# A change to a kernel

A Trainium2 kernel in raw Bass. Each change is traced through the code before it is run; then its result is given, and at the end why.

## The inputs

From the reference program:

~~~python
D_MODEL = 1024
BATCH = 1
SEQ = 512
DEPTH = 1
HEAD_DIM = 64
N_MOBA_HEADS = 6
N_FOX_HEADS = 6
CONV_CH = 256
MOBA_W = N_MOBA_HEADS * HEAD_DIM
FOX_W = N_FOX_HEADS * HEAD_DIM
MIX_W = MOBA_W + FOX_W + CONV_CH
SPLIT_SIZES = [MOBA_W, MOBA_W, MOBA_W, FOX_W, FOX_W, FOX_W, N_FOX_HEADS, CONV_CH, CONV_CH, CONV_CH]
IN_W = int(sum(SPLIT_SIZES))
SPLIT_IDX = [int(v) for v in np.cumsum(SPLIT_SIZES)[:-1]]
MOBA_BLOCK = 256
MOBA_TOPK = 3
MOBA_Q_CHUNK = 32
FOX_Q_BLOCK = 128
CONV_WIDTH = 3
REL_BUCKETS = 32
REL_MAX_DIST = 128
D_FF = -(-8 * D_MODEL // (3 * 256)) * 256
RMS_EPS = 1e-6
kernel_name = "hybrid_moba_fox_shortconv_block"
_drawn_inputs = setup_inputs
def setup_inputs(seed: int = 0) -> dict:
    key = jax.random.key(seed)
    ks = jax.random.split(key, 14)
    f32 = jnp.float32
    nrm = lambda k, shape, s: (jax.random.normal(k, shape, f32) * s).astype(f32)
    return {
        "x": nrm(ks[0], (BATCH, SEQ, D_MODEL), 1.0),
        "w_in": nrm(ks[1], (DEPTH, D_MODEL, IN_W), D_MODEL ** -0.5),
        "b_f": 2.0 + nrm(ks[2], (DEPTH, N_FOX_HEADS), 0.1),
        "conv_w": nrm(ks[3], (DEPTH, CONV_WIDTH, CONV_CH), CONV_WIDTH ** -0.5),
        "w_out": nrm(ks[4], (DEPTH, MIX_W, D_MODEL), MIX_W ** -0.5),
        "rel_bias": nrm(ks[5], (REL_BUCKETS, N_MOBA_HEADS), 0.5),
        "g_pre_mix": 1.0 + nrm(ks[6], (DEPTH, D_MODEL), 0.05),
        "g_post_mix": 1.0 + nrm(ks[7], (DEPTH, D_MODEL), 0.05),
        "g_pre_ffn": 1.0 + nrm(ks[8], (DEPTH, D_MODEL), 0.05),
        "g_post_ffn": 1.0 + nrm(ks[9], (DEPTH, D_MODEL), 0.05),
        "w_gate": nrm(ks[10], (DEPTH, D_MODEL, D_FF), D_MODEL ** -0.5),
        "w_up": nrm(ks[11], (DEPTH, D_MODEL, D_FF), D_MODEL ** -0.5),
        "w_down": nrm(ks[12], (DEPTH, D_FF, D_MODEL), D_FF ** -0.5),
    }
def setup_inputs(seed=0):
    import zlib
    import numpy as np
    out = dict(_drawn_inputs(seed))
    spreads = {}
    factors = {'b_f': 18.787}
    for name, (base, spread) in spreads.items():
        noise = np.random.default_rng([zlib.crc32(name.encode()), seed]).standard_normal(out[name].shape)
        drawn = base * np.exp(spread * noise) if base else spread * noise
        out[name] = __import__('jax').numpy.asarray(drawn.astype(out[name].dtype))
    for name, factor in factors.items():
        out[name] = (out[name] * factor).astype(out[name].dtype)
    return out
~~~

## The kernel

This version passes the check below. Parts that the changes do not touch are left out, as marked.

~~~python
from contextlib import ExitStack
import concourse.bass as bass
from concourse import mybir
ALU = mybir.AluOpType
ACT = mybir.ActivationFunctionType
F32 = mybir.dt.float32
F32R = mybir.dt.float32r
BF16 = mybir.dt.bfloat16
P = 128
SEQ = 512
D = 1024
TT = SEQ // P
KT = D // P
DH = 64
N_MOBA = 6
N_FOX = 6
PAIRS = (N_MOBA + N_FOX) // 2
MOBA_PAIRS = N_MOBA // 2
CONV_CH = 256
D_FF = 2816
FT = D_FF // P
MOBA_W = N_MOBA * DH
FOX_W = N_FOX * DH
EPS = 1e-6
SCALE = DH ** -0.5
MASKED = -1.0e30
BUCKETS = 32
REL = 640
U_WOUT = 24
U_GU = U_WOUT + KT
U_DOWN = U_GU + 2 * FT
WOUT_ORDER = [6, 0, 1, 2, 3, 4, 7, 5]
RAW = 4
LOOP_DOWN = 16
LAST = FT - LOOP_DOWN
PROJ = (0, 1)
SBANK = (2, 3)
TBANK = (4, 5)
OBANK = 6
VTBANK = 7
MIX_BANKS = (2, 0, 2, 0)
GU_BANKS = ((6, 7), (2, 3))
DOWN_BANKS = (0, 4, 6, 2)
STEPS = 8 * PAIRS
def group(p, j):
    return j if p == 0 else 4 + 3 * (p - 1) + j
F_GROUP = 3
CONV_GROUP = group(PAIRS, 0)
GROUPS = CONV_GROUP + 6
def unit_group(u):
    return group(u // 3, u % 3)
def has_hi(G):
    return G != F_GROUP and G < CONV_GROUP and (G if G < 3 else G - 4) % 3 != 2
def finished(g):
    if g < 0:
        return []
    p, s = divmod(g, 8)
    if p < PAIRS - 1:
        return [group(p + 1, j) for j in range(3) if (8 * j + 7) // 3 == s]
    if p == PAIRS - 1:
        return [CONV_GROUP + m for m in range(6) if (8 * m + 7) // 6 == s]
    return []
def splits_at(g):
    if g < 0:
        return []
    p, s = divmod(g, 8)
    if p < PAIRS - 1:
        ahead = {0: 3 * (p + 1) + 1, 3: 3 * (p + 1) + 2, 5: 3 * (p + 2)}
        if p == PAIRS - 2:
            ahead[7] = 3 * PAIRS + 1
    else:
        ahead = dict(zip((0, 1, 2, 3, 5, 6, 7, 8), range(3 * PAIRS + 2, U_WOUT + 4)))
        s = g - 8 * (PAIRS - 1)
    return [ahead[s]] if s in ahead else []
def hybrid_block(nc, x, w_in_units, w_f, b_f, conv_w, w_out, rel_bias, bucket_onehot, g_pre_mix, g_post_mix,
                 g_pre_ffn, g_post_ffn, w_gate_units, w_up_units, w_down, out):
    rel_rows = nc.dram_tensor("rel_rows", (N_MOBA, REL), F32, kind="Internal")
    cum_rows = nc.dram_tensor("cum_rows", (N_FOX, SEQ), F32, kind="Internal")
    with ExitStack() as ctx:
        def sem(name):
            return ctx.enter_context(nc.semaphore(name))
        base = (nc.sbuf_base + 63) // 64 * 64
        KB = 1024
        def at(name, offset, shape, dt=F32):
            return nc.alloc_sbuf_tensor_at(name, shape, dt, offset=base + offset)
# ... lines 86 to 114 left out
        q_hl, q_lh, k_hl = [None] * 2, [None] * 2, [None] * 2
# ... lines 116 to 146 left out
        g_mix_c = at("g_mix_c", o, [P, KT]); o += 32
        conv_w_c = at("conv_w_c", o, [P, 2, 3]); o += 32
        wf_raw = at("wf_raw", o, [P, KT, N_FOX]); o += 192
        wf_hi = at("wf_hi", o, [P, KT, N_FOX], F32R); o += 192
        wf_lo = at("wf_lo", o, [P, KT, N_FOX], F32R); o += 192
        eps = at("eps", o, [P, 1]); o += 32
        bf_c = at("bf_c", o, [N_FOX, 1]); o += 32
        relb = at("relb", o, [BUCKETS, N_MOBA]); o += 32
        sumsq = at("sumsq", o, [P, 4, TT]); o += 64
        std = at("std", o, [P, 4, TT]); o += 64
        rstd = at("rstd", o, [P, 4, TT]); o += 64
        neg_max = at("neg_max", o, [P, STEPS]); o += 192
        row_sum = at("row_sum", o, [P, STEPS]); o += 192
        row_inv = at("row_inv", o, [P, STEPS]); o += 192
        assert base + o <= nc.sbuf_usable_end, (base + o, nc.sbuf_usable_end)
        onehot = at("onehot", a + 62 * KB, [BUCKETS, REL])
        rel_row = at("rel_row", a + 65 * KB, [N_MOBA, REL])
        f_z = at("f_z", a + 16 * KB, [N_FOX, SEQ])
        f_abs = at("f_abs", a + 8 * KB, [N_FOX, SEQ])
        f_log = at("f_log", a + 10 * KB, [N_FOX, SEQ])
        f_one = at("f_one", a + 12 * KB, [N_FOX, SEQ])
        f_cum = at("f_cum", 74 * KB, [N_FOX, SEQ])
        bank = ctx.enter_context(nc.psum_tensor("bank", [P, 8, SEQ], F32))
        x_in = [sem(f"x_in{t}") for t in range(TT)]
        tables_in = sem("tables_in")
        small_in = sem("small_in")
        raw_in = [sem(f"raw_in{n}") for n in range(RAW)]
        bias_in = [sem(f"bias_in{n}") for n in range(2)]
        rel_out = sem("rel_out")
        cum_out = sem("cum_out")
        g_mix_in = sem("g_mix_in")
        g_ffn_in = sem("g_ffn_in")
        out_done = sem("out_done")
        consts_done = sem("consts_done")
        rel_done = sem("rel_done")
        rel_copied = sem("rel_copied")
        sq_done = sem("sq_done")
        std_done = sem("std_done")
# ... lines 185 to 191 left out
        wf_hi_done = sem("wf_hi_done")
        wf_lo_done = sem("wf_lo_done")
        proj_done = sem("proj_done")
        proj_hi = sem("proj_hi")
        proj_read = sem("proj_read")
# ... lines 197 to 200 left out
        f_z_done = sem("f_z_done")
        f_log_done = sem("f_log_done")
        f_cum_done = sem("f_cum_done")
        s_done = sem("s_done")
# ... lines 205 to 236 left out
        def norm_no(n, t):
            return {SQ1: t + 1, SQ2: TT + 2 * t + 1, SQ3: TT + 2 * t + 2, SQ4: 3 * TT + t + 1}[n]
# ... lines 239 to 248 left out
        def _(sp):
            def load(u, src, free_value=None):
                if free_value is not None:
                    sp.wait_ge(lo_done, free_value)
                sp.dma_start(raw[u % RAW][:, :, :], src).then_inc(raw_in[u % RAW], 16)
            def unit(w, n):
                return w[n].rearrange("p (k n) -> p k n", n=P)
            def rows(w, k):
                return w[P * k:P * (k + 1), :].rearrange("p (k n) -> p k n", n=P)
            for t in range(TT):
                sp.dma_start(x_sb[:, t, :], x[P * t:P * (t + 1), :]).then_inc(x_in[t], 16)
            for u in range(U_WOUT):
                load(u, unit(w_in_units, u), u - RAW + 1 if u >= RAW else None)
            for n, k in enumerate(WOUT_ORDER):
                load(U_WOUT + n, rows(w_out, k), U_WOUT + n - RAW + 1)
            with sp.Fori(0, FT // 2) as i:
                for j in range(4):
                    w = (w_gate_units, w_up_units)[j % 2]
                    load(U_GU + j, w[bass.ds(i * 2 + j // 2, 1)].rearrange("o p (k n) -> (o p) k n", n=P),
                         i * 4 + (U_GU + j - RAW + 1))
            with sp.Fori(0, LOOP_DOWN // 4) as i:
                for j in range(4):
                    load(U_DOWN + j, w_down[bass.ds(i * (4 * P) + P * j, P), :].rearrange("p (k n) -> p k n", n=P),
                         i * 4 + (U_DOWN + j - RAW + 1))
            for f in range(LOOP_DOWN, FT):
                load(U_DOWN + f, rows(w_down, f), U_DOWN + f - RAW + 1)
            for t in range(TT):
                sp.wait_ge(y_done, t + 1)
                sp.dma_start(out[P * t:P * (t + 1), :], ff_y[:, t, :]).then_inc(out_done, 16)
            sp.wait_ge(out_done, 16 * TT)
        @block.gpsimd
        def _(pool):
            nc.gpsimd.memset(ident[:, :], 1.0).then_inc(consts_done, 1)
            nc.gpsimd.memset(ident_b[:, :], 1.0).then_inc(consts_done, 1)
            nc.gpsimd.memset(mask_b[:, :], 0.0).then_inc(consts_done, 1)
            nc.gpsimd.memset(eps[:, :], EPS).then_inc(consts_done, 1)
            pool.wait_ge(consts_done, 3)
            for m in (ident, ident_b):
                nc.gpsimd.affine_select(out=m[:, :], in_=m[:, :], compare_op=ALU.is_equal, fill=0.0, base=0,
                                        pattern=[[-1, P]], channel_multiplier=1).then_inc(consts_done, 1)
            nc.gpsimd.affine_select(out=mask_b[:, :], in_=mask_b[:, :], compare_op=ALU.is_ge, fill=MASKED, base=0,
                                    pattern=[[-1, P]], channel_multiplier=1).then_inc(consts_done, 1)
            nc.gpsimd.memset(f_one[:, :], 1.0).then_inc(consts_done, 1)
            pool.wait_ge(sq_done, TT)
            for m in (v_hi[0], v_lo[0], v_hi[1], v_lo[1]):
                nc.gpsimd.memset(m[:, :, 1, :].bitcast(F32), 0.0).then_inc(consts_done, 1)
            pool.wait_ge(rel_copied, 2)
            pool.dma_start(rel_rows.ap(), rel_row[:, :]).then_inc(rel_out, 16)
            for p in range(PAIRS):
                s = p % 2
                if p == 0:
                    pool.wait_ge(rel_out, 16)
                if p == MOBA_PAIRS:
                    pool.wait_ge(cum_out, 16)
                if p >= 2:
                    pool.wait_ge(biased, 8 * (p - 1))
                for h in range(2):
                    if p < MOBA_PAIRS:
                        src = bass.AP(rel_rows, (2 * p + h) * REL, [[1, P], [1, SEQ]])
                    else:
                        src = bass.AP(cum_rows, (2 * (p - MOBA_PAIRS) + h) * SEQ, [[0, P], [1, SEQ]])
                    pool.dma_start(bias[:, s, h, :], src).then_inc(bias_in[s], 16)
                pool.wait_ge(proj_read, group(p, 0) + 1)
                if p == 0:
                    pool.wait_ge(consts_done, 11)
                for n in range(4):
                    h, to = divmod(n, 2)
                    if 4 * p + n:
                        pool.wait_ge(swapped, 4 * p + n)
                    nc.gpsimd.tensor_copy(q_lh[s][DH * to:DH * (to + 1), h, :],
                                          q_hl[s][DH - DH * to:P - DH * to, h, :]).then_inc(swapped, 1)
                if p == 0:
                    pool.wait_ge(f_cum_done, 1)
                    pool.dma_start(cum_rows.ap(), f_cum[:, :]).then_inc(cum_out, 16)
            pool.wait_ge(pv_done, 2 * PAIRS)
            pool.wait_ge(biased, STEPS)
            pool.dma_start(g_post_mix_b[:, :], g_post_mix.partition_broadcast(P)).then_inc(g_mix_in, 16)
            pool.dma_start(g_pre_ffn_b[:, :], g_pre_ffn.partition_broadcast(P)).then_inc(g_mix_in, 16)
            pool.wait_ge(sq_done, 3 * TT)
            pool.dma_start(g_post_ffn_b[:, :], g_post_ffn.partition_broadcast(P)).then_inc(g_ffn_in, 16)
        @block.scalar
        def _(act_e):
            def split(u, value=None):
                hi, _ = split_slot(u)
                v = u if value is None else value
                act_e.wait_ge(raw_in[u % RAW], 16 * (v // RAW + 1) if value is None else value)
                nc.scalar.copy(hi[:, :, :], raw[u % RAW][:, :, :]).then_inc(hi_done, 1)
            def sum_squares(n, t, src, junk):
                nc.scalar.activation(junk, src, ACT.Square, accum_out=sumsq[:, n, t:t + 1]).then_inc(sq_done, 1)
                act_e.wait_ge(sq_done, norm_no(n, t))
                nc.scalar.activation(std[:, n, t:t + 1], sumsq[:, n, t:t + 1], ACT.Sqrt, bias=eps[:, :],
                                     scale=1.0 / D).then_inc(std_done, 1)
            act_e.dma_start(relb[:, :], rel_bias).then_inc(tables_in, 16)
            act_e.dma_start(onehot[:, :], bucket_onehot).then_inc(tables_in, 16)
            act_e.dma_start(g_mix_c[:, :], g_pre_mix).then_inc(small_in, 16)
            act_e.dma_start(bf_c[:, :], b_f).then_inc(small_in, 16)
            act_e.dma_start(conv_w_c[:, :, :], conv_w).then_inc(small_in, 16)
            act_e.dma_start(wf_raw[:, :, :], w_f).then_inc(small_in, 16)
            act_e.wait_ge(consts_done, 4)
            for t in range(TT):
                act_e.wait_ge(x_in[t], 16)
                sum_squares(SQ1, t, x_sb[:, t, :], squares[:, :])
            split(0)
            act_e.wait_ge(small_in, 64)
            for k in range(KT):
                act_e.wait_ge(xT_done, k + 1)
                nc.scalar.activation(hn_hi[:, k, :], bank[:, 2 + k % 6, :], ACT.Copy,
                                     scale=g_mix_c[:, k:k + 1]).then_inc(hn_hi_done, 1)
            split(1)
            split(2)
            nc.scalar.copy(wf_hi[:, :, :], wf_raw[:, :, :]).then_inc(wf_hi_done, 1)
            split(3)
            def evac_hi(G):
                if G == F_GROUP or G >= CONV_GROUP:
                    return
                p, j = (0, G) if G < 3 else ((G - 4) // 3 + 1, (G - 4) % 3)
                if j == 2:
                    return
                act_e.wait_ge(proj_done, G + 1)
                if p >= 2 and j == 0:
                    act_e.wait_ge(s_done, 8 * (p - 1))
                dst = (q_hl, k_hl)[j][p % 2]
                for h in range(2):
                    last = nc.scalar.activation(dst[0:DH, h, :], bank[DH * h:DH * (h + 1), PROJ[G % 2], :], ACT.Copy,
                                                scale=SCALE if j == 0 else 1.0)
                last.then_inc(proj_hi, 1)
            def evac_v(p):
                act_e.wait_ge(vT_done, p + 1)
                if p >= 2:
                    act_e.wait_ge(pv_done, 2 * (p - 1))
                nc.scalar.copy(v_hi[p % 2][:, :, 0:3:2, :],
                               bank[:, VTBANK, :].rearrange("p (j h d) -> p j h d", j=TT, h=2)).then_inc(v_hi_done, 1)
            def evac_pT(g):
                i = g % 4
                act_e.wait_ge(t_done, g + 1)
                if g >= 4:
                    act_e.wait_ge(pv_done, g // 4)
                nc.scalar.copy(pT_hi[:, 0:i + 1, P * i:P * (i + 1)],
                               bank[:, TBANK[g % 2], 0:P * (i + 1)].rearrange("p (j q) -> p j q", q=P)
                               ).then_inc(pT_hi_done, 1)
            def evac_o(p):
                act_e.wait_ge(pv_done, 2 * p + 2)
                nc.scalar.copy(cat_hi[:, p, :], bank[:, OBANK, :]).then_inc(o_hi, 1)
            def forget_log():
                act_e.wait_ge(f_z_done, 2)
                nc.scalar.activation(f_abs[:, :], f_abs[:, :], ACT.Exp, scale=-1.0).then_inc(f_log_done, 1)
                act_e.wait_ge(f_log_done, 1)
                nc.scalar.activation(f_log[:, :], f_abs[:, :], ACT.Ln, bias=1.0).then_inc(f_log_done, 1)
            evac_hi(group(0, 0))
            evac_hi(group(0, 1))
            forget_log()
            conv_hi_at = {5: 0, 8: 1}
            for g in range(STEPS + 2):
                p, s = divmod(g, 8)
# ... lines 403 to 410 left out
                for u in splits_at(g):
                    if 4 <= u:
                        act_e.wait_ge(proj_done, unit_group(u - 4) + 1)
                    split(u)
                if g >= 1:
                    for G in finished(g - 1):
                        evac_hi(G)
                if p < PAIRS and s == 2:
                    evac_v(p)
                if 1 <= g <= STEPS:
                    evac_pT(g - 1)
                if g >= 9 and (g - 9) % 8 == 1:
                    evac_o((g - 9) // 8)
                if g - 8 * (PAIRS - 1) in conv_hi_at:
                    c = conv_hi_at[g - 8 * (PAIRS - 1)]
                    act_e.wait_ge(proj_read, CONV_GROUP + 3 * c + 3)
                    nc.scalar.copy(cat_hi[:, 6 + c, :], conv_o[:, :]).then_inc(conv_hi, 1)
            act_e.wait_ge(pv_done, 2 * PAIRS - 2)
            split(U_WOUT + 4)
            act_e.wait_ge(t_done, STEPS)
# ... lines 431 to 436 left out
            def evac_h2(t):
                for b in range(2):
                    act_e.wait_ge(h2T_done, 2 * t + b + 1)
                    nc.scalar.copy(hn_hi[:, 4 * b:4 * b + 4, P * t:P * (t + 1)],
                                   bank[:, TBANK[b], :].rearrange("p (k q) -> p k q", q=P)).then_inc(h2_hi, 1)
# ... lines 442 to 466 left out
            def act_split(f, n):
                dst = act_hi[:, n, :] if n < 2 else lact_hi[:, n - 2, :]
                nc.scalar.copy(dst, act[:, f, :]).then_inc(act_hi_done, 1)
# ... lines 470 to 505 left out
        def _(dve):
            def split(u, value=None):
                hi, lo = split_slot(u)
                dve.wait_ge(hi_done, u + 1 if value is None else value)
                nc.vector.tensor_tensor(lo[:, :, :], raw[u % RAW][:, :, :], hi[:, :, :],
                                        ALU.subtract).then_inc(lo_done, 1)
            def inverse_std(n, t):
                dve.wait_ge(std_done, norm_no(n, t))
                nc.vector.reciprocal(rstd[:, n, t:t + 1], std[:, n, t:t + 1]).then_inc(rstd_done, 1)
                dve.wait_ge(rstd_done, norm_no(n, t))
            dve.wait_ge(rel_done, 1)
            nc.vector.tensor_copy(rel_row[:, 0:SEQ], bank[0:N_MOBA, 0, :]).then_inc(rel_copied, 1)
            nc.vector.tensor_copy(rel_row[:, SEQ:REL], bank[0:N_MOBA, 1, 0:REL - SEQ]).then_inc(rel_copied, 1)
            for t in range(TT):
                inverse_std(SQ1, t)
                nc.vector.tensor_scalar(xn[:, t, :], x_sb[:, t, :], rstd[:, SQ1, t:t + 1], None,
                                        ALU.mult).then_inc(xn_done, 1)
            split(0)
            dve.wait_ge(small_in, 64)
            for k in range(KT):
                dve.wait_ge(hn_hi_done, k + 1)
                nc.vector.scalar_tensor_tensor(out=hn_lo[:, k, :], in0=bank[:, 2 + k % 6, :],
                                               scalar=g_mix_c[:, k:k + 1], in1=hn_hi[:, k, :], op0=ALU.mult,
                                               op1=ALU.subtract).then_inc(hn_lo_done, 1)
            split(1)
            split(2)
# ... lines 532 to 535 left out
            def conv_tail(G):
# ... lines 537 to 556 left out
                else:
                    dve.wait_ge(conv_step, 4 * c + 4)
                    if c > 0:
                        dve.wait_ge(conv_lo, c)
                    nc.vector.tensor_tensor(conv_o[:, :], src, conv_y[:, :], ALU.mult).then_inc(proj_read, 1)
            def evac_lo(G):
                if G >= CONV_GROUP:
                    conv_tail(G)
                    return
                p, j = (0, G) if G < 3 else ((G - 4) // 3 + 1, (G - 4) % 3)
                src = bank[:, PROJ[G % 2], :]
                if G == F_GROUP:
                    dve.wait_ge(proj_done, G + 1)
                    nc.vector.tensor_scalar(f_z[:, :], src[0:N_FOX, :], bf_c[:, :], None, ALU.add
                                            ).then_inc(proj_read, 1)
                    dve.wait_ge(proj_read, G + 1)
                    nc.vector.tensor_scalar(f_abs[:, :], f_z[:, :], -1.0, None, ALU.mult).then_inc(f_z_done, 1)
                    dve.wait_ge(f_z_done, 1)
                    nc.vector.tensor_tensor(f_abs[:, :], f_z[:, :], f_abs[:, :], ALU.max).then_inc(f_z_done, 1)
                    dve.wait_ge(f_log_done, 2)
                    nc.vector.scalar_tensor_tensor(out=f_z[:, :], in0=f_z[:, :], scalar=0.0, in1=f_log[:, :],
                                                   op0=ALU.min, op1=ALU.subtract).then_inc(f_z_done, 1)
                    dve.wait_ge(f_z_done, 3)
                    dve.wait_ge(consts_done, 8)
                    nc.vector.tensor_tensor_scan(f_cum[:, :], f_one[:, :], f_z[:, :], 0.0, ALU.mult,
                                                 ALU.subtract).then_inc(f_cum_done, 1)
                elif j == 2:
                    dve.wait_ge(proj_done, G + 1)
                    if p >= 1:
                        dve.wait_ge(vT_done, p)
                    else:
                        dve.wait_ge(sq_done, TT)
                    nc.vector.tensor_copy(vT[:, :], src).then_inc(proj_read, 1)
                else:
                    dst = (q_hl, k_hl)[j][p % 2]
                    dve.wait_ge(proj_hi, 2 * p + j + 1)
                    for h in range(2):
                        last = nc.vector.scalar_tensor_tensor(
                            out=dst[DH:P, h, :], in0=src[DH * h:DH * (h + 1), :], scalar=SCALE if j == 0 else 1.0,
                            in1=dst[0:DH, h, :], op0=ALU.mult, op1=ALU.subtract)
                    last.then_inc(proj_read, 1)
            def evac_v(p):
                dve.wait_ge(v_hi_done, p + 1)
                nc.vector.tensor_tensor(v_lo[p % 2][:, :, 0:3:2, :],
                                        bank[:, VTBANK, :].rearrange("p (j h d) -> p j h d", j=TT, h=2),
                                        v_hi[p % 2][:, :, 0:3:2, :], ALU.subtract).then_inc(v_lo_done, 1)
            def evac_pT(g):
                i = g % 4
                dve.wait_ge(pT_hi_done, g + 1)
                nc.vector.tensor_tensor(pT_lo[:, 0:i + 1, P * i:P * (i + 1)],
                                        bank[:, TBANK[g % 2], 0:P * (i + 1)].rearrange("p (j q) -> p j q", q=P),
                                        pT_hi[:, 0:i + 1, P * i:P * (i + 1)], ALU.subtract).then_inc(pT_lo_done, 1)
            def evac_o(p):
                dve.wait_ge(o_hi, p + 1)
                nc.vector.tensor_tensor(cat_lo[:, p, :], bank[:, OBANK, :], cat_hi[:, p, :], ALU.subtract
                                        ).then_inc(o_lo, 1)
            for G in range(F_GROUP + 1):
                evac_lo(G)
            conv_lo_at = {6: 0, 9: 1}
            for g in range(STEPS + 2):
                p, s = divmod(g, 8)
                if g < STEPS:
                    i, h = g % 4, (g // 4) % 2
                    n = P * (i + 1)
                    dve.wait_ge(s_done, g + 1)
                    if s == 0:
                        dve.wait_ge(bias_in[p % 2], 32 * (p // 2 + 1))
# ... lines 624 to 629 left out
                        out=logits[:, g % 2, 0:n], in0=bank[:, SBANK[g % 2], 0:n], in1=bias_ap,
                        scale=-1.0, scalar=3.0e38, op0=ALU.add, op1=ALU.min,
                        accum_out=neg_max[:, g:g + 1]).then_inc(biased, 1)
                for G in finished(g - 2):
                    if has_hi(G):
                        evac_lo(G)
                for G in finished(g - 1):
                    if not has_hi(G):
                        evac_lo(G)
                for u in splits_at(g - 1):
                    split(u)
                if p < PAIRS and s == 3:
                    evac_v(p)
                if g < STEPS:
                    dve.wait_ge(exp_done, g + 1)
                    nc.vector.reciprocal(row_inv[:, g:g + 1], row_sum[:, g:g + 1]).then_inc(inv_done, 1)
                    dve.wait_ge(inv_done, g + 1)
                    nc.vector.tensor_scalar(probs[:, g % 2, 0:n], probs[:, g % 2, 0:n], row_inv[:, g:g + 1], None,
                                            ALU.mult).then_inc(normed, 1)
                if 1 <= g <= STEPS:
                    evac_pT(g - 1)
# ... lines 651 to 729 left out
            for t in range(TT):
                inverse_std(SQ4, t)
                b = DOWN_BANKS[t]
                nc.vector.scalar_tensor_tensor(out=ff_y[:, t, :], in0=bank[:, b:b + 2, :].rearrange("p a n -> p (a n)"),
                                               scalar=rstd[:, SQ4, t:t + 1], in1=g_post_ffn_b[:, :], op0=ALU.mult,
                                               op1=ALU.mult).then_inc(ff_normed, 1)
                dve.wait_ge(ff_normed, t + 1)
                nc.vector.tensor_tensor(ff_y[:, t, :], ff_y[:, t, :], x_sb[:, t, :], ALU.add).then_inc(y_done, 1)
        @block.tensor
        def _(pe):
            def product(out_ap, st, mv, first, last, check=False):
                (sh, sl), (mh, ml) = st, mv
                nc.tensor.matmul(out_ap, sh, mh, start=first, stop=False, skip_group_check=check)
                nc.tensor.matmul(out_ap, sh, ml, start=False, stop=False, skip_group_check=check)
                return nc.tensor.matmul(out_ap, sl, mh, start=False, stop=last, skip_group_check=check)
            pe.wait_ge(tables_in, 32)
            nc.tensor.matmul(bank[0:N_MOBA, 0, :], relb[:, :], onehot[:, 0:SEQ], start=True, stop=True)
            nc.tensor.matmul(bank[0:N_MOBA, 1, 0:REL - SEQ], relb[:, :], onehot[:, SEQ:REL], start=True, stop=True
                             ).then_inc(rel_done, 1)
            pe.wait_ge(consts_done, 5)
            for t in range(TT):
                pe.wait_ge(xn_done, t + 1)
                for k in range(6):
                    mm = nc.tensor.transpose(bank[:, 2 + k, P * t:P * (t + 1)], xn[:, t, P * k:P * (k + 1)],
                                             ident[:, :])
                    if t == TT - 1:
                        mm.then_inc(xT_done, 1)
            for k in range(6, KT):
                pe.wait_ge(hn_lo_done, k - 5)
                for t in range(TT):
                    mm = nc.tensor.transpose(bank[:, 2 + k % 6, P * t:P * (t + 1)], xn[:, t, P * k:P * (k + 1)],
                                             ident[:, :])
                mm.then_inc(xT_done, 1)
            def proj_step(G, u, k):
                if k == 0:
                    pe.wait_ge(lo_done, u + 1)
                    if G >= 2:
                        pe.wait_ge(proj_read, G - 1)
                hi, lo = w_hi[u % 4], w_lo[u % 4]
                mm = product(bank[:, PROJ[G % 2], :], (hi[:, k, :], lo[:, k, :]), (hn_hi[:, k, :], hn_lo[:, k, :]),
                             k == 0, k == KT - 1)
                if k == KT - 1:
                    mm.then_inc(proj_done, 1)
            pe.wait_ge(rel_copied, 2)
            for j in range(3):
                for k in range(KT):
                    if j == 0:
                        pe.wait_ge(hn_lo_done, k + 1)
                    proj_step(group(0, j), j, k)
            pe.wait_ge(wf_lo_done, 1)
            pe.wait_ge(proj_read, F_GROUP - 1)
            for k in range(KT):
                mm = product(bank[0:P, PROJ[F_GROUP % 2], :][0:N_FOX], (wf_hi[:, k, :], wf_lo[:, k, :]),
                             (hn_hi[:, k, :], hn_lo[:, k, :]), k == 0, k == KT - 1)
            mm.then_inc(proj_done, 1)
            def logits_step(g):
                p, s = divmod(g, 8)
                h, i = divmod(s, 4)
                n = P * (i + 1)
                if s == 0:
                    pe.wait_ge(proj_read, group(p, 1) + 1)
                    pe.wait_ge(swapped, 4 * p + 4)
                if g >= 2:
# ... lines 793 to 795 left out
                k_ap = k_hl[p % 2][:, h, 0:n]
                nc.tensor.matmul(bank[:, b, 0:n], q_hl[p % 2][:, h, q], k_ap, start=True, stop=False,
                                 skip_group_check=True)
                nc.tensor.matmul(bank[:, b, 0:n], q_lh[p % 2][:, h, q], k_ap, start=False, stop=False,
                                 skip_group_check=True)
                nc.tensor.matmul(bank[:, b, P * i:n], ident_b[:, :], mask_b[:, :], start=False, stop=True,
                                 skip_group_check=True).then_inc(s_done, 1)
            def transpose_step(g):
                i = g % 4
                pe.wait_ge(normed, g + 1)
                if g >= 2:
                    pe.wait_ge(pT_lo_done, g - 1)
                for j in range(i + 1):
                    mm = nc.tensor.transpose(bank[:, TBANK[g % 2], P * j:P * (j + 1)],
                                             probs[:, g % 2, P * j:P * (j + 1)], ident[:, :])
                mm.then_inc(t_done, 1)
            def pv(head):
                p, h = divmod(head, 2)
# ... lines 814 to 832 left out
            def mix_part(t, n):
                k = WOUT_ORDER[n]
                if t == 0:
                    pe.wait_ge(lo_done, U_WOUT + n + 1)
                    if k < PAIRS:
                        pe.wait_ge(o_lo, k + 1)
                    else:
                        pe.wait_ge(conv_lo, k - PAIRS + 1)
                hi, lo = split_slot(U_WOUT + n)
                for h in range(2):
                    c = slice(4 * h, 4 * h + 4)
                    mm = product(bank[:, MIX_BANKS[t] + h, :],
                                 (cat_hi[:, k, P * t:P * (t + 1)], cat_lo[:, k, P * t:P * (t + 1)]),
                                 (hi[:, c, :].rearrange("p k n -> p (k n)"), lo[:, c, :].rearrange("p k n -> p (k n)")),
                                 n == 0, n == KT - 1)
                if t == TT - 1 and n < 7:
                    mm.then_inc(mix_unit_used, 1)
                if n == KT - 1:
                    mm.then_inc(mix_done, 1)
# ... lines 852 to 875 left out
            def h2_tokens(t):
                pe.wait_ge(h2_done, t + 1)
                for b in range(2):
                    if t >= 1:
                        pe.wait_ge(h2_lo, 2 * t - 1 + b)
                    else:
                        pe.wait_ge(pT_lo_done, STEPS)
                    for k in range(4 * b, 4 * b + 4):
                        mm = nc.tensor.transpose(bank[:, TBANK[b], P * (k % 4):P * (k % 4 + 1)],
                                                 mix_y[:, t % 2, P * k:P * (k + 1)], ident[:, :])
                    mm.then_inc(h2T_done, 1)
            for t in range(1, TT):
                if t == 1:
                    pe.wait_ge(proj_read, GROUPS)
                else:
                    pe.wait_ge(mix_normed, t - 1)
                for n in range(KT):
                    mix_part(t, n)
                    if n == 6:
                        h2_tokens(t - 1)
            def ff_half(slot, b, tokens):
                for k in range(KT):
                    mm = product(bank[:, b, tokens], (slot[0][:, k, :], slot[1][:, k, :]),
                                 (hn_hi[:, k, tokens], hn_lo[:, k, tokens]), k == 0, k == KT - 1)
                return mm
            pe.wait_ge(lo_done, U_GU + 2)
            pe.wait_ge(h2_lo, 2 * (TT - 1))
            pe.wait_ge(o_lo, PAIRS)
            pe.wait_ge(v_lo_done, PAIRS)
            early, late, every = slice(0, SEQ - P), slice(SEQ - P, SEQ), slice(0, SEQ)
            g0, u0 = split_slot(U_GU), split_slot(U_GU + 1)
# ... lines 907 to 949 left out
            for t in range(TT):
                for n in range(LAST):
# ... lines 952 to 954 left out
                    mm = down((last_hi[n], last_lo[n]), (lact_hi[:, n, :], lact_lo[:, n, :]), t, False,
                              n == LAST - 1)
                mm.then_inc(down_tile, 1)
def bucket_table():
    import math
    import numpy as np
    dist = np.maximum(np.arange(REL) - (P - 1), 0)
    exact = BUCKETS // 2
    far = np.log(np.maximum(dist, 1).astype(np.float32) / np.float32(exact)) / np.float32(math.log(128 / exact))
    large = np.minimum(exact + (far * np.float32(BUCKETS - exact)).astype(np.int32), BUCKETS - 1)
    bucket = np.where(dist < exact, dist, large)
    return (np.arange(BUCKETS)[:, None] == bucket[None, :]).astype(np.float32)
def kernel(x, w_in, b_f, conv_w, w_out, rel_bias, g_pre_mix, g_post_mix, g_pre_ffn, g_post_ffn, w_gate, w_up,
           w_down):
    import numpy as np
    import concourse.bacc as bacc
    from concourse.bass_utils import run_bass_kernel_spmd
    def units(w):
        w = np.asarray(w)
        n = w.shape[1] // P
        return np.ascontiguousarray(w.reshape(KT, P, n, P).transpose(2, 1, 0, 3).reshape(n, P, KT * P))
    w = np.asarray(w_in)[0]
    fox0 = 3 * MOBA_W
    conv0 = fox0 + 3 * FOX_W + N_FOX
    starts = [base + P * p + j * MOBA_W for base in (0, fox0) for p in range(MOBA_PAIRS) for j in range(3)]
    starts += [conv0 + P * c + CONV_CH * m for c in range(2) for m in (1, 2, 0)]
    tiles = np.concatenate([w[:, s:s + P] for s in starts], axis=1)
    w_f = w[:, fox0 + 3 * FOX_W:conv0].reshape(KT, P, N_FOX).transpose(1, 0, 2)
    arrays = {
        "x": np.asarray(x)[0],
        "w_in_units": units(tiles),
        "w_f": w_f,
        "b_f": np.asarray(b_f).reshape(N_FOX, 1),
        "conv_w": np.asarray(conv_w)[0].reshape(3, 2, P).transpose(2, 1, 0),
        "w_out": np.asarray(w_out)[0],
        "rel_bias": np.asarray(rel_bias),
        "bucket_onehot": bucket_table(),
        "g_pre_mix": np.asarray(g_pre_mix).reshape(KT, P).T,
        "g_post_mix": np.asarray(g_post_mix).reshape(D),
        "g_pre_ffn": np.asarray(g_pre_ffn).reshape(D),
        "g_post_ffn": np.asarray(g_post_ffn).reshape(D),
        "w_gate_units": units(np.asarray(w_gate)[0]),
        "w_up_units": units(np.asarray(w_up)[0]),
        "w_down": np.asarray(w_down)[0],
    }
    nc = bacc.Bacc("TRN2", target_bir_lowering=False, num_devices=1)
    ins, args = {}, []
    for name, a in arrays.items():
        a = np.ascontiguousarray(a)
        ins[f"in_{name}"] = a
        args.append(nc.dram_tensor(f"in_{name}", a.shape, mybir.dt.from_np(a.dtype), kind="ExternalInput").ap())
    out = nc.dram_tensor("out", (SEQ, D), F32, kind="ExternalOutput").ap()
    hybrid_block(nc, *args, out)
    r = run_bass_kernel_spmd(nc, [ins], core_ids=[0])
    return r.results[0]["out"].reshape(1, SEQ, D)
~~~

## The check

Each version is built for the chip and then run in the instruction-level simulator with its race detector on. The run must end, and the outputs must be finite and agree with the reference within bounds. A version can fail by a data race, a semaphore race, a deadlock, NaN or inf, wrong values, a read of memory that it has not written, or a refusal by the build. The simulator fills memory that was never written with NaN and refuses most reads of bytes that still belong to an earlier tile.

## Change 1, to the kernel above

~~~diff
--- before.py
+++ after.py
@@ -65,11 +65,9 @@
         return []
     p, s = divmod(g, 8)
     if p < PAIRS - 1:
-        ahead = {0: 3 * (p + 1) + 1, 3: 3 * (p + 1) + 2, 5: 3 * (p + 2)}
-        if p == PAIRS - 2:
-            ahead[7] = 3 * PAIRS + 1
+        ahead = {0: 3 * p + 5, 4: 3 * p + 6, 5: 3 * p + 7}
     else:
-        ahead = dict(zip((0, 1, 2, 3, 5, 6, 7, 8), range(3 * PAIRS + 2, U_WOUT + 4)))
+        ahead = dict(zip((0, 1, 2, 3, 4, 6, 7, 8), range(3 * PAIRS + 2, U_WOUT + 4)))
         s = g - 8 * (PAIRS - 1)
     return [ahead[s]] if s in ahead else []
 def hybrid_block(nc, x, w_in_units, w_f, b_f, conv_w, w_out, rel_bias, bucket_onehot, g_pre_mix, g_post_mix,
@@ -151,7 +149,7 @@
         wf_lo = at("wf_lo", o, [P, KT, N_FOX], F32R); o += 192
         eps = at("eps", o, [P, 1]); o += 32
         bf_c = at("bf_c", o, [N_FOX, 1]); o += 32
-        relb = at("relb", o, [BUCKETS, N_MOBA]); o += 32
+        relb = at("relb", o, [BUCKETS + 1, N_MOBA]); o += 32
         sumsq = at("sumsq", o, [P, 4, TT]); o += 64
         std = at("std", o, [P, 4, TT]); o += 64
         rstd = at("rstd", o, [P, 4, TT]); o += 64
@@ -159,17 +157,18 @@
         row_sum = at("row_sum", o, [P, STEPS]); o += 192
         row_inv = at("row_inv", o, [P, STEPS]); o += 192
         assert base + o <= nc.sbuf_usable_end, (base + o, nc.sbuf_usable_end)
-        onehot = at("onehot", a + 62 * KB, [BUCKETS, REL])
+        onehot = at("onehot", a + 62 * KB, [BUCKETS + 1, REL])
         rel_row = at("rel_row", a + 65 * KB, [N_MOBA, REL])
-        f_z = at("f_z", a + 16 * KB, [N_FOX, SEQ])
-        f_abs = at("f_abs", a + 8 * KB, [N_FOX, SEQ])
-        f_log = at("f_log", a + 10 * KB, [N_FOX, SEQ])
-        f_one = at("f_one", a + 12 * KB, [N_FOX, SEQ])
+        f_one = at("f_one", 56 * KB, [N_FOX, SEQ])
+        f_log = at("f_log", 58 * KB, [N_FOX, SEQ])
+        f_abs = at("f_abs", 70 * KB, [N_FOX, SEQ])
+        f_z = at("f_z", 72 * KB, [N_FOX, SEQ])
         f_cum = at("f_cum", 74 * KB, [N_FOX, SEQ])
         bank = ctx.enter_context(nc.psum_tensor("bank", [P, 8, SEQ], F32))
         x_in = [sem(f"x_in{t}") for t in range(TT)]
         tables_in = sem("tables_in")
         small_in = sem("small_in")
+        wf_in = sem("wf_in")
         raw_in = [sem(f"raw_in{n}") for n in range(RAW)]
         bias_in = [sem(f"bias_in{n}") for n in range(2)]
         rel_out = sem("rel_out")
@@ -178,6 +177,7 @@
         g_ffn_in = sem("g_ffn_in")
         out_done = sem("out_done")
         consts_done = sem("consts_done")
+        after_set = sem("after_set")
         rel_done = sem("rel_done")
         rel_copied = sem("rel_copied")
         sq_done = sem("sq_done")
@@ -257,7 +257,16 @@
                 return w[P * k:P * (k + 1), :].rearrange("p (k n) -> p k n", n=P)
             for t in range(TT):
                 sp.dma_start(x_sb[:, t, :], x[P * t:P * (t + 1), :]).then_inc(x_in[t], 16)
-            for u in range(U_WOUT):
+            load(0, unit(w_in_units, 0))
+            sp.dma_start(g_mix_c[:, :], g_pre_mix).then_inc(small_in, 16)
+            sp.dma_start(bf_c[:, :], b_f).then_inc(small_in, 16)
+            sp.dma_start(conv_w_c[:, :, :], conv_w).then_inc(small_in, 16)
+            load(1, unit(w_in_units, 1))
+            load(2, unit(w_in_units, 2))
+            sp.dma_start(relb[0:BUCKETS, :], rel_bias).then_inc(tables_in, 16)
+            sp.dma_start(onehot[:, :], bucket_onehot).then_inc(tables_in, 16)
+            sp.dma_start(wf_raw[:, :, :], w_f).then_inc(wf_in, 16)
+            for u in range(3, U_WOUT):
                 load(u, unit(w_in_units, u), u - RAW + 1 if u >= RAW else None)
             for n, k in enumerate(WOUT_ORDER):
                 load(U_WOUT + n, rows(w_out, k), U_WOUT + n - RAW + 1)
@@ -278,11 +287,11 @@
             sp.wait_ge(out_done, 16 * TT)
         @block.gpsimd
         def _(pool):
+            nc.gpsimd.memset(eps[:, :], EPS).then_inc(consts_done, 1)
             nc.gpsimd.memset(ident[:, :], 1.0).then_inc(consts_done, 1)
             nc.gpsimd.memset(ident_b[:, :], 1.0).then_inc(consts_done, 1)
             nc.gpsimd.memset(mask_b[:, :], 0.0).then_inc(consts_done, 1)
-            nc.gpsimd.memset(eps[:, :], EPS).then_inc(consts_done, 1)
-            pool.wait_ge(consts_done, 3)
+            pool.wait_ge(consts_done, 4)
             for m in (ident, ident_b):
                 nc.gpsimd.affine_select(out=m[:, :], in_=m[:, :], compare_op=ALU.is_equal, fill=0.0, base=0,
                                         pattern=[[-1, P]], channel_multiplier=1).then_inc(consts_done, 1)
@@ -310,7 +319,7 @@
                     pool.dma_start(bias[:, s, h, :], src).then_inc(bias_in[s], 16)
                 pool.wait_ge(proj_read, group(p, 0) + 1)
                 if p == 0:
-                    pool.wait_ge(consts_done, 11)
+                    pool.wait_ge(consts_done, 12)
                 for n in range(4):
                     h, to = divmod(n, 2)
                     if 4 * p + n:
@@ -338,24 +347,20 @@
                 act_e.wait_ge(sq_done, norm_no(n, t))
                 nc.scalar.activation(std[:, n, t:t + 1], sumsq[:, n, t:t + 1], ACT.Sqrt, bias=eps[:, :],
                                      scale=1.0 / D).then_inc(std_done, 1)
-            act_e.dma_start(relb[:, :], rel_bias).then_inc(tables_in, 16)
-            act_e.dma_start(onehot[:, :], bucket_onehot).then_inc(tables_in, 16)
-            act_e.dma_start(g_mix_c[:, :], g_pre_mix).then_inc(small_in, 16)
-            act_e.dma_start(bf_c[:, :], b_f).then_inc(small_in, 16)
-            act_e.dma_start(conv_w_c[:, :, :], conv_w).then_inc(small_in, 16)
-            act_e.dma_start(wf_raw[:, :, :], w_f).then_inc(small_in, 16)
-            act_e.wait_ge(consts_done, 4)
+            nc.scalar.preload_act_table(ACT.Sqrt)
+            act_e.wait_ge(consts_done, 1)
             for t in range(TT):
                 act_e.wait_ge(x_in[t], 16)
                 sum_squares(SQ1, t, x_sb[:, t, :], squares[:, :])
             split(0)
-            act_e.wait_ge(small_in, 64)
+            act_e.wait_ge(small_in, 48)
             for k in range(KT):
                 act_e.wait_ge(xT_done, k + 1)
                 nc.scalar.activation(hn_hi[:, k, :], bank[:, 2 + k % 6, :], ACT.Copy,
                                      scale=g_mix_c[:, k:k + 1]).then_inc(hn_hi_done, 1)
             split(1)
             split(2)
+            act_e.wait_ge(wf_in, 16)
             nc.scalar.copy(wf_hi[:, :, :], wf_raw[:, :, :]).then_inc(wf_hi_done, 1)
             split(3)
             def evac_hi(G):
@@ -395,8 +400,9 @@
                 act_e.wait_ge(f_log_done, 1)
                 nc.scalar.activation(f_log[:, :], f_abs[:, :], ACT.Ln, bias=1.0).then_inc(f_log_done, 1)
             evac_hi(group(0, 0))
+            split(4)
             evac_hi(group(0, 1))
-            forget_log()
+            nc.scalar.preload_act_table_set("natural_log_exp_and_others")
             conv_hi_at = {5: 0, 8: 1}
             for g in range(STEPS + 2):
                 p, s = divmod(g, 8)
@@ -417,6 +423,8 @@
                         evac_hi(G)
                 if p < PAIRS and s == 2:
                     evac_v(p)
+                if g == 1:
+                    forget_log()
                 if 1 <= g <= STEPS:
                     evac_pT(g - 1)
                 if g >= 9 and (g - 9) % 8 == 1:
@@ -513,15 +521,13 @@
                 dve.wait_ge(std_done, norm_no(n, t))
                 nc.vector.reciprocal(rstd[:, n, t:t + 1], std[:, n, t:t + 1]).then_inc(rstd_done, 1)
                 dve.wait_ge(rstd_done, norm_no(n, t))
-            dve.wait_ge(rel_done, 1)
-            nc.vector.tensor_copy(rel_row[:, 0:SEQ], bank[0:N_MOBA, 0, :]).then_inc(rel_copied, 1)
-            nc.vector.tensor_copy(rel_row[:, SEQ:REL], bank[0:N_MOBA, 1, 0:REL - SEQ]).then_inc(rel_copied, 1)
+            nc.vector.memset(relb[BUCKETS:BUCKETS + 1, :], MASKED).then_inc(after_set, 1)
             for t in range(TT):
                 inverse_std(SQ1, t)
                 nc.vector.tensor_scalar(xn[:, t, :], x_sb[:, t, :], rstd[:, SQ1, t:t + 1], None,
                                         ALU.mult).then_inc(xn_done, 1)
             split(0)
-            dve.wait_ge(small_in, 64)
+            dve.wait_ge(small_in, 48)
             for k in range(KT):
                 dve.wait_ge(hn_hi_done, k + 1)
                 nc.vector.scalar_tensor_tensor(out=hn_lo[:, k, :], in0=bank[:, 2 + k % 6, :],
@@ -565,22 +571,7 @@
                     return
                 p, j = (0, G) if G < 3 else ((G - 4) // 3 + 1, (G - 4) % 3)
                 src = bank[:, PROJ[G % 2], :]
-                if G == F_GROUP:
-                    dve.wait_ge(proj_done, G + 1)
-                    nc.vector.tensor_scalar(f_z[:, :], src[0:N_FOX, :], bf_c[:, :], None, ALU.add
-                                            ).then_inc(proj_read, 1)
-                    dve.wait_ge(proj_read, G + 1)
-                    nc.vector.tensor_scalar(f_abs[:, :], f_z[:, :], -1.0, None, ALU.mult).then_inc(f_z_done, 1)
-                    dve.wait_ge(f_z_done, 1)
-                    nc.vector.tensor_tensor(f_abs[:, :], f_z[:, :], f_abs[:, :], ALU.max).then_inc(f_z_done, 1)
-                    dve.wait_ge(f_log_done, 2)
-                    nc.vector.scalar_tensor_tensor(out=f_z[:, :], in0=f_z[:, :], scalar=0.0, in1=f_log[:, :],
-                                                   op0=ALU.min, op1=ALU.subtract).then_inc(f_z_done, 1)
-                    dve.wait_ge(f_z_done, 3)
-                    dve.wait_ge(consts_done, 8)
-                    nc.vector.tensor_tensor_scan(f_cum[:, :], f_one[:, :], f_z[:, :], 0.0, ALU.mult,
-                                                 ALU.subtract).then_inc(f_cum_done, 1)
-                elif j == 2:
+                if j == 2:
                     dve.wait_ge(proj_done, G + 1)
                     if p >= 1:
                         dve.wait_ge(vT_done, p)
@@ -595,6 +586,22 @@
                             out=dst[DH:P, h, :], in0=src[DH * h:DH * (h + 1), :], scalar=SCALE if j == 0 else 1.0,
                             in1=dst[0:DH, h, :], op0=ALU.mult, op1=ALU.subtract)
                     last.then_inc(proj_read, 1)
+            def forget_z():
+                dve.wait_ge(proj_done, F_GROUP + 1)
+                nc.vector.tensor_scalar(f_z[:, :], bank[0:N_FOX, PROJ[F_GROUP % 2], :], bf_c[:, :], None, ALU.add
+                                        ).then_inc(proj_read, 1)
+                dve.wait_ge(proj_read, F_GROUP + 1)
+                nc.vector.tensor_scalar(f_abs[:, :], f_z[:, :], -1.0, None, ALU.mult).then_inc(f_z_done, 1)
+                dve.wait_ge(f_z_done, 1)
+                nc.vector.tensor_tensor(f_abs[:, :], f_z[:, :], f_abs[:, :], ALU.max).then_inc(f_z_done, 1)
+            def forget_cum():
+                dve.wait_ge(f_log_done, 2)
+                nc.vector.scalar_tensor_tensor(out=f_z[:, :], in0=f_z[:, :], scalar=0.0, in1=f_log[:, :],
+                                               op0=ALU.min, op1=ALU.subtract).then_inc(f_z_done, 1)
+                dve.wait_ge(f_z_done, 3)
+                dve.wait_ge(consts_done, 8)
+                nc.vector.tensor_tensor_scan(f_cum[:, :], f_one[:, :], f_z[:, :], 0.0, ALU.mult,
+                                             ALU.subtract).then_inc(f_cum_done, 1)
             def evac_v(p):
                 dve.wait_ge(v_hi_done, p + 1)
                 nc.vector.tensor_tensor(v_lo[p % 2][:, :, 0:3:2, :],
@@ -610,11 +617,20 @@
                 dve.wait_ge(o_hi, p + 1)
                 nc.vector.tensor_tensor(cat_lo[:, p, :], bank[:, OBANK, :], cat_hi[:, p, :], ALU.subtract
                                         ).then_inc(o_lo, 1)
-            for G in range(F_GROUP + 1):
-                evac_lo(G)
+            evac_lo(group(0, 0))
+            evac_lo(group(0, 1))
+            dve.wait_ge(rel_done, 1)
+            nc.vector.tensor_copy(rel_row[:, 0:SEQ], bank[0:N_MOBA, OBANK, :]).then_inc(rel_copied, 1)
+            nc.vector.tensor_copy(rel_row[:, SEQ:REL], bank[0:N_MOBA, VTBANK, 0:REL - SEQ]).then_inc(rel_copied, 1)
+            evac_lo(group(0, 2))
+            split(4)
+            forget_z()
             conv_lo_at = {6: 0, 9: 1}
             for g in range(STEPS + 2):
                 p, s = divmod(g, 8)
+                for G in finished(g - 2):
+                    if has_hi(G):
+                        evac_lo(G)
                 if g < STEPS:
                     i, h = g % 4, (g // 4) % 2
                     n = P * (i + 1)
@@ -630,16 +646,15 @@
                         out=logits[:, g % 2, 0:n], in0=bank[:, SBANK[g % 2], 0:n], in1=bias_ap,
                         scale=-1.0, scalar=3.0e38, op0=ALU.add, op1=ALU.min,
                         accum_out=neg_max[:, g:g + 1]).then_inc(biased, 1)
-                for G in finished(g - 2):
-                    if has_hi(G):
-                        evac_lo(G)
+                for u in splits_at(g - 1):
+                    split(u)
                 for G in finished(g - 1):
                     if not has_hi(G):
                         evac_lo(G)
-                for u in splits_at(g - 1):
-                    split(u)
                 if p < PAIRS and s == 3:
                     evac_v(p)
+                if g == 5:
+                    forget_cum()
                 if g < STEPS:
                     dve.wait_ge(exp_done, g + 1)
                     nc.vector.reciprocal(row_inv[:, g:g + 1], row_sum[:, g:g + 1]).then_inc(inv_done, 1)
@@ -742,10 +757,6 @@
                 nc.tensor.matmul(out_ap, sh, mh, start=first, stop=False, skip_group_check=check)
                 nc.tensor.matmul(out_ap, sh, ml, start=False, stop=False, skip_group_check=check)
                 return nc.tensor.matmul(out_ap, sl, mh, start=False, stop=last, skip_group_check=check)
-            pe.wait_ge(tables_in, 32)
-            nc.tensor.matmul(bank[0:N_MOBA, 0, :], relb[:, :], onehot[:, 0:SEQ], start=True, stop=True)
-            nc.tensor.matmul(bank[0:N_MOBA, 1, 0:REL - SEQ], relb[:, :], onehot[:, SEQ:REL], start=True, stop=True
-                             ).then_inc(rel_done, 1)
             pe.wait_ge(consts_done, 5)
             for t in range(TT):
                 pe.wait_ge(xn_done, t + 1)
@@ -770,12 +781,20 @@
                              k == 0, k == KT - 1)
                 if k == KT - 1:
                     mm.then_inc(proj_done, 1)
-            pe.wait_ge(rel_copied, 2)
-            for j in range(3):
+            def relative_rows():
+                pe.wait_ge(tables_in, 32)
+                pe.wait_ge(after_set, 1)
+                nc.tensor.matmul(bank[0:N_MOBA, OBANK, :], relb[:, :], onehot[:, 0:SEQ], start=True, stop=True)
+                nc.tensor.matmul(bank[0:N_MOBA, VTBANK, 0:REL - SEQ], relb[:, :], onehot[:, SEQ:REL], start=True,
+                                 stop=True).then_inc(rel_done, 1)
+            for j in range(2):
                 for k in range(KT):
                     if j == 0:
                         pe.wait_ge(hn_lo_done, k + 1)
                     proj_step(group(0, j), j, k)
+            relative_rows()
+            for k in range(KT):
+                proj_step(group(0, 2), 2, k)
             pe.wait_ge(wf_lo_done, 1)
             pe.wait_ge(proj_read, F_GROUP - 1)
             for k in range(KT):
@@ -796,8 +815,11 @@
                 k_ap = k_hl[p % 2][:, h, 0:n]
                 nc.tensor.matmul(bank[:, b, 0:n], q_hl[p % 2][:, h, q], k_ap, start=True, stop=False,
                                  skip_group_check=True)
-                nc.tensor.matmul(bank[:, b, 0:n], q_lh[p % 2][:, h, q], k_ap, start=False, stop=False,
-                                 skip_group_check=True)
+                mm = nc.tensor.matmul(bank[:, b, 0:n], q_lh[p % 2][:, h, q], k_ap, start=False,
+                                      stop=p < MOBA_PAIRS, skip_group_check=True)
+                if p < MOBA_PAIRS:
+                    mm.then_inc(s_done, 1)
+                    return
                 nc.tensor.matmul(bank[:, b, P * i:n], ident_b[:, :], mask_b[:, :], start=False, stop=True,
                                  skip_group_check=True).then_inc(s_done, 1)
             def transpose_step(g):
@@ -891,7 +913,7 @@
                     pe.wait_ge(mix_normed, t - 1)
                 for n in range(KT):
                     mix_part(t, n)
-                    if n == 6:
+                    if n == 5:
                         h2_tokens(t - 1)
             def ff_half(slot, b, tokens):
                 for k in range(KT):
@@ -963,7 +985,8 @@
     far = np.log(np.maximum(dist, 1).astype(np.float32) / np.float32(exact)) / np.float32(math.log(128 / exact))
     large = np.minimum(exact + (far * np.float32(BUCKETS - exact)).astype(np.int32), BUCKETS - 1)
     bucket = np.where(dist < exact, dist, large)
-    return (np.arange(BUCKETS)[:, None] == bucket[None, :]).astype(np.float32)
+    bucket = np.where(np.arange(REL) < P - 1, BUCKETS, bucket)
+    return (np.arange(BUCKETS + 1)[:, None] == bucket[None, :]).astype(np.float32)
 def kernel(x, w_in, b_f, conv_w, w_out, rel_bias, g_pre_mix, g_post_mix, g_pre_ffn, g_post_ffn, w_gate, w_up,
            w_down):
     import numpy as np
~~~

### Trace

**Step 1. Hunks in order.**
- `splits_at`: units split at other steps; touches raw, w_hi/w_lo, `hi_done`, `lo_done`.
- `relb`, `onehot`: 33 rows. `f_one`, `f_log`, `f_abs`, `f_z` move to 56, 58, 70, 72 KB.
- New semaphores `wf_in`, `after_set`.
- Sync queue takes the small DMAs; scalar queue loses them.
- Pool: `eps` memset first, waits 3→4 and 11→12.
- ScalarE: table preloads, `small_in` 48, `wf_in` 16, early `split(4)`, `forget_log` at g=1.
- VectorE: memset of relb row 32; relative-row copies later from banks 6 and 7; `forget_z`, `forget_cum`; `evac_lo` and splits reordered.
- PE: `relative_rows` after two projections, in banks 6 and 7; MoBA logits without the mask matmul; `h2_tokens` after n=5.
- Host: bucket 32 marks future positions.

**Step 2. Split schedule.** Do the units still come once each, in order? Before the loop, 0 to 4. Block p=0: g=0→5, 4→6, 5→7. p=1: 8, 9, 10. p=4: 17, 18, 19. Block 5 starts at 3*6+2=20 and runs to 27 on steps 0,1,2,3,4,6,7,8. Then `split(U_WOUT + 4)` is 28. The sequence is whole, so `raw_in` and `lo_done` counts hold.

**Step 3. Slot reuse.** `split(4)` overwrites slot 0 without its own `proj_done` wait. It follows `evac_hi(group(0, 0))`, which waits `proj_done` 1, the end of unit 0's matmuls. VectorE's `split(4)` waits `hi_done` 5, which carries that order. In the loop, u=5 waits `proj_done` 2, u=6 waits 3, u=7 at g=5 waits 5 (group 4, finished at step 2). u=10 at g=13 waits for unit 6, finished at g=10. u=24 at g=44 waits for unit 20, conv m=2, finished at step 3 of the block. Each awaited projection belongs to an earlier step.

**Step 4. Arrival before use.** Block 0 needs unit 4 at step 2 and unit 5 at step 5; VectorE splits 5 at g=1. Block 1 needs 6, 7 from its start and 8 at step 5: split at g=5, 6 and 9. The last block needs unit 20 from chunk 16, step 2; VectorE splits it at g=41. Unit 23 is needed at chunk 40, step 6; its split is at g=44. No cycle appears here: `load(4)` waits `lo_done` 1, from `split(0)`.

**Step 5. Constants counter.** Four memsets bring 4, ident 5, ident_b 6, mask_b 7, `f_one` 8, four v memsets 12. ScalarE needs only `eps`, now first on Pool, so 1 matches it. PE's 5 is ident. The scan's 8 is `f_one`. `wait_ge(consts_done, 12)` covers all before `swapped`, which gates logits. The count of 4 before `affine_select` also closes the old looseness of waiting for 3.

**Step 6. DMA counters.** `small_in` gets three DMAs, 48, and both waits ask the full 48. `tables_in` gets 32 from two. `wf_raw` has `wf_in` 16 before `wf_hi`. The Trainium skill's "DMA: Bandwidth & Descriptors" says only the full increment means landed; every wait uses the full total.

**Step 7. The 33rd row.** The DMA fills `relb[0:BUCKETS, :]`, the memset row 32, so they are disjoint; a start at partition 32 is a quadrant boundary. 6 × 4 = 24 bytes fits the 32 reserved. PE waits `tables_in` 32 and `after_set` 1 before reading either. onehot takes 2560 bytes, from a+62 KB to a+64.5 KB, short of rel_row at a+65 KB. The contraction over 33 rows of finite numbers gives MASKED only where the one-hot is in row 32; elsewhere it adds zero.

**Step 8. Causality.** Is masking lost for MoBA? The bias source is `rel_rows[part + c]`; bucket index 127 is distance 0 in `bucket_table`. Indices below 127 are future keys, exactly those set to bucket 32. Distance 0 stays real. So the bias can replace `mask_b` provided `bias_ap` reads columns reversed; that view lies in left-out lines, but the old relative bias required the same distance map. The negated value 1e30 stays under the 3.0e38 given as `scalar`. The second matmul has `stop=p < MOBA_PAIRS` and still increments `s_done` once. FoX heads keep the mask matmul.

**Step 9. Banks 6 and 7.** They held transposes k=4 and 5. PE's loop waits `hn_lo_done` up to 8 in group 0 before `relative_rows`, so those were read. The next owner is V. rel copies precede `evac_lo(group(0, 2))` on VectorE, whose queue is strict FIFO by "TensorE: Matmul & The Clock Gate", and vT comes from that evacuation. The `v_tokens` wait is left out. Removing `pe.wait_ge(rel_copied, 2)` is consistent, since banks 0 and 1 no longer hold rel rows.

**Step 10. Forget gate.** `proj_read` runs 1, 2, 3, then `forget_z` 4, so the `F_GROUP + 1` wait matches. ScalarE's `forget_log` at g=1 waits `f_z_done` 2, set before VectorE's loop. `forget_cum` at g=5 waits `f_log_done` 2. Pool's p=0 tail waits `f_cum_done` before p=1 swaps; logits 8 needs them, g=5 does not. The chain ends.

Do 56 to 74 KB overlap live buffers? The owners' lines are left out, so neither a clash nor its absence is provable. The same reservation applies to onehot, now read beside earlier-phase writes such as xn.

**Step 11. VectorE reorder.** `evac_lo` for `finished(g - 2)` before logits g waits `proj_hi`, produced in ScalarE's iteration g-1. Group 5 finishes at g=5, hi at 6, lo at 7; nothing there needs `biased` of g=7 in the printed lines. For p≥2, ScalarE's wait `s_done` 8*(p-1) frees q_hl before the low half is written. The split-before-evac swap is harmless at g=42: unit 21's hi comes from ScalarE's g=41.

**Step 12. h2 move.** `h2_tokens(t - 1)` waits `h2_done` t and, from t=2 on, `h2_lo`, both for earlier token tiles, whose mixes are complete. For t=3 only six `mix_unit_used` increments precede it instead of seven. A cycle needs a split awaiting 7 ahead of tile 1 or 2 work; the splits that wait on `mix_unit_used` are left out, so this remains open but unsupported.

**Step 13. Weighing.** No printed line yields a failure. The riskiest new access is `relative_rows` reusing banks 6 and 7, closed on entry by `pe.wait_ge(hn_lo_done, k + 1)` and on exit by rel copies ahead of vT. Remaining risk is hidden overlay of the moved buffers, a race, then the h2 cycle. A pass is forecast.

Verdict before the run: it passes the check (chance of passing: 75 in 100).

### Result

The version passed the check.

## Why change 1 passed

A near version failed with a data race:

~~~text
RaceCondition: Single-core race (core 0)
READ(wf_raw_130) without proper synchronization with prior op WRITE(wf_raw_130) that updates wf_in to 16, but this READ only waited on wf_in >= 0. The prior op is SDMA packets on HWDGE queue of SP (qSPDynamicHW) engines 0,1,2,3,4,5,6,7,8,9,10,11,12,13,14,15 (#12 on engine 0).
Prior Instruction I-164 :  SP DMACopy out=[dt.float32@wf_raw_130_set:[[48, 128], [1, 48]]] in=[dt.float32@in_w_f_set:[[48, 128], [1, 48]]] queue=qSPDynamicHW mode=Copy oob_is_err=True cce_op=AluOpType.bypass single_packet=False ant_dge_precooked=True  update:S[wf_in]+=16
[cut]
~~~

From that version to this one:

~~~diff
--- before.py
+++ after.py
@@ -361,4 +361,5 @@
             split(1)
             split(2)
+            act_e.wait_ge(wf_in, 16)
             nc.scalar.copy(wf_hi[:, :, :], wf_raw[:, :, :]).then_inc(wf_hi_done, 1)
             split(3)
~~~

The weak spot is the move of the small loads. Before, `wf_raw` was one of four DMAs counted on `small_in`, and ScalarE's `act_e.wait_ge(small_in, 64)` covered it. Now three DMAs count there, the wait is 48, and `wf_raw` has its own `wf_in`, loaded from the sync queue after the one-hot table. ScalarE's `nc.scalar.copy(wf_hi[:, :, :], wf_raw[:, :, :])` therefore needs a new wait, and `act_e.wait_ge(wf_in, 16)` directly in front of it supplies the full count of the one DMA.

The near version differs by that line alone. Its message names the pair's DMA, `wf_raw` written with `update:S[wf_in]+=16`, and a reader that "only waited on wf_in >= 0". The reading instruction's text is cut; likely it is the `wf_hi` copy, the read the added wait precedes. The rule comes from the message, and the skill page on DMA agrees: only the full 16 means all data landed. The waits on `small_in` and `raw_in` ahead of the copy count other DMAs, all issued before `wf_raw`'s.

On a chip. No chip run of this version is shown, and a pass in the simulator leaves that open.

The trace in hindsight. Step 6 decided it: "`wf_raw` has `wf_in` 16 before `wf_hi`", though it did not name the removed `small_in` 64 as the earlier cover.

False: step 4, "Block 1 needs 6, 7 from its start": unit 7 starts at chunk 8, step 2. Step 5, "closes the old looseness of waiting for 3": the old first three memsets were exactly the tiles selected; 4 is needed because `eps` now comes first. Step 9, "The next owner is V": true of bank 7 (`VTBANK`); bank 6 is `OBANK`, which next holds the PV output.

The pass settles, for the simulator, the moved buffers of step 10 and the h2 cycle of step 12. Steps 8 to 10 and 12 rested partly on left-out lines.

To carry over. When a DMA is moved from a shared semaphore to its own and the shared wait is lowered, check that each reader of its destination waits for the new semaphore's full count, or for work that follows such a wait.
